# A change to a kernel

A Trainium2 kernel in Tile. Each change is traced through the code before it is run; then its result is given, and at the end why.

## The inputs

From the reference program:

~~~python
D_MODEL = 1024
BATCH = 1
SEQ = 1024
DEPTH = 1
GM_WIDTH = D_MODEL
GM_GROUPS = 8
GM_GROUP_DIM = GM_WIDTH // GM_GROUPS
GM_CHUNK = 128
SSM_D_INNER = 2 * D_MODEL
SSM_HEAD_DIM = 64
SSM_HEADS = SSM_D_INNER // SSM_HEAD_DIM
SSM_GROUPS = 8
SSM_HEADS_PER_GROUP = SSM_HEADS // SSM_GROUPS
SSM_STATE = 128
SSM_CONV = 4
SSM_CHUNK = 128
SSM_CONV_DIM = SSM_D_INNER + 2 * SSM_GROUPS * SSM_STATE
N_BRANCH = 2
SPLITS = (
    GM_WIDTH,
    2 * GM_WIDTH,
    3 * GM_WIDTH,
    3 * GM_WIDTH + SSM_D_INNER,
    3 * GM_WIDTH + SSM_D_INNER + SSM_CONV_DIM,
    3 * GM_WIDTH + SSM_D_INNER + SSM_CONV_DIM + SSM_HEADS,
    3 * GM_WIDTH + SSM_D_INNER + SSM_CONV_DIM + SSM_HEADS + D_MODEL,
)
N_IN = 3 * GM_WIDTH + SSM_D_INNER + SSM_CONV_DIM + SSM_HEADS + N_BRANCH * D_MODEL
EPS = 1e-6
kernel_name = "hybrid_gmlp_ssd_gated_merge"
_drawn_inputs = setup_inputs
def setup_inputs(seed: int = 0) -> dict:
    key = jax.random.key(seed)
    ks = jax.random.split(key, 24)
    nrm = jax.random.normal
    L, D = DEPTH, D_MODEL
    dt0 = jnp.exp(jax.random.uniform(ks[10], (L, SSM_HEADS), minval=np.log(1e-3), maxval=np.log(1e-1)))
    return {
        "x": nrm(ks[0], (BATCH, SEQ, D), jnp.float32),
        "c": nrm(ks[1], (BATCH, D), jnp.float32),
        "ada_w": nrm(ks[2], (L, D, 3 * D), jnp.float32) * D ** -0.5,
        "ada_b": 0.01 * nrm(ks[3], (L, 3 * D), jnp.float32),
        "norm_w": 1.0 + 0.1 * nrm(ks[4], (L, D), jnp.float32),
        "w_in": nrm(ks[5], (L, D, N_IN), jnp.float32) * D ** -0.5,
        "gm_ln_w": 1.0 + 0.1 * nrm(ks[6], (L, GM_WIDTH), jnp.float32),
        "gm_ln_b": 0.01 * nrm(ks[7], (L, GM_WIDTH), jnp.float32),
        "gm_ws": nrm(ks[8], (L, GM_GROUPS, GM_CHUNK, GM_CHUNK), jnp.float32) * GM_CHUNK ** -0.5,
        "gm_bs": 1.0 + 0.1 * nrm(ks[9], (L, GM_GROUPS, GM_CHUNK), jnp.float32),
        "conv_w": nrm(ks[11], (L, SSM_CONV, SSM_CONV_DIM), jnp.float32) * SSM_CONV ** -0.5,
        "conv_b": 0.01 * nrm(ks[12], (L, SSM_CONV_DIM), jnp.float32),
        "dt_bias": dt0 + jnp.log(-jnp.expm1(-dt0)),
        "a_log": jnp.log(jax.random.uniform(ks[13], (L, SSM_HEADS), minval=1.0, maxval=16.0)),
        "d_skip": 1.0 + 0.1 * nrm(ks[14], (L, SSM_HEADS), jnp.float32),
        "ssm_norm_w": 1.0 + 0.1 * nrm(ks[15], (L, SSM_D_INNER), jnp.float32),
        "w_proj_a": nrm(ks[16], (L, GM_WIDTH, D), jnp.float32) * GM_WIDTH ** -0.5,
        "w_proj_b": nrm(ks[17], (L, SSM_D_INNER, D), jnp.float32) * SSM_D_INNER ** -0.5,
        "w_out": nrm(ks[18], (L, D, D), jnp.float32) * D ** -0.5,
        "final_norm_w": 1.0 + 0.1 * nrm(ks[19], (D,), jnp.float32),
    }
def setup_inputs(seed=0):
    import zlib
    import numpy as np
    out = dict(_drawn_inputs(seed))
    spreads = {}
    factors = {'ada_b': 5.493,
     'gm_ln_w': 3.422,
     'gm_ln_b': 39.527,
     'conv_b': 24.003,
     'd_skip': 20.294,
     'gm_bs': 2.72}
    for name, (base, spread) in spreads.items():
        noise = np.random.default_rng([zlib.crc32(name.encode()), seed]).standard_normal(out[name].shape)
        drawn = base * np.exp(spread * noise) if base else spread * noise
        out[name] = __import__('jax').numpy.asarray(drawn.astype(out[name].dtype))
    for name, factor in factors.items():
        out[name] = (out[name] * factor).astype(out[name].dtype)
    return out
~~~

## The kernel

This version passes the check below. Parts that the changes do not touch are left out, as marked.

~~~python
from contextlib import ExitStack
import concourse.bass as bass
import concourse.tile as tile
from concourse import mybir
from concourse._compat import with_exitstack
from concourse.masks import make_identity
F32 = mybir.dt.float32
F32R = mybir.dt.float32r
I32 = mybir.dt.int32
AF = mybir.ActivationFunctionType
ALU = mybir.AluOpType
PSUM = bass.MemoryType.PSUM
DRAM = bass.MemoryType.DRAM
P = 128
D = 1024
S = 1024
KT = D // P
NCH = S // P
NG = 8
HPG = 4
NH = 32
HD = 64
EPS = 1e-6
COL_U, COL_V, COL_ZG = 0, 1024, 2048
COL_Z = 3072
COL_XBC = 5120
COL_DT = 9216
COL_GA, COL_GB = 9248, 10272
@with_exitstack
def hybrid_kernel(
    ctx: ExitStack,
    tc: tile.TileContext,
    x, c, ada_w, ada_b, norm_w, w_in, gm_ln_w, gm_ln_b, gm_ws, gm_bs, conv_w, conv_b,
    dt_bias, a_log, d_skip, ssm_norm_w, w_proj_a, w_proj_b, w_out, final_norm_w,
    out,
):
    nc = tc.nc
    V, A, G, PE = nc.vector, nc.scalar, nc.gpsimd, nc.tensor
    ctx.enter_context(nc.allow_non_contiguous_dma(reason="small parameter vectors"))
    x, out = x[0], out[0]
    ada_w, w_in, gm_ws, gm_bs = ada_w[0], w_in[0], gm_ws[0], gm_bs[0]
    w_proj_a, w_proj_b, w_out = w_proj_a[0], w_proj_b[0], w_out[0]
# ... lines 43 to 49 stand in the diff
    ya_d = [dt_([P, S], f"ya_d{g}") for g in range(NG)]
    mt_d = [dt_([P, S], f"mt_d{g}") for g in range(NG)]
    yb_d = [dt_([P, S], f"yb_d{n}") for n in range(2 * NG)]
    wo_d = [dt_([P, 7, 512], f"wo_d{k}") for k in range(4)]
    th_d = dt_([2 * D, S], "th_d")
    dt_d = dt_([P, 512], "dt_d")
    wb_d = [dram.tile([P, 5, 2, 512], F32, name=f"wb_d{k}", tag=f"wb_d{k}") for k in range(KT)]
    s_d = [dt_([P, 4, 6, 256], f"s_d{g}") for g in range(NG)]
    bt_d = [dt_([NCH, 4, 32, P], f"bt_d{g}") for g in range(NG)]
    const = ctx.enter_context(tc.tile_pool(name="const", bufs=1))
    def cst(shape, name, dt=F32):
        return const.tile(shape, dt, name=name, tag=name)
    edge = ctx.enter_context(tc.tile_pool(name="edge", bufs=1, side="right"))
    def edg(shape, name):
        return edge.tile(shape, F32, name=name, tag=name)
    pin = tc.keep_in_program_order
    def mm(acc, l, r, first=True, last=True):
        pin(PE.matmul(acc, l, r, start=first, stop=last))
    def tp(dst, src, idn):
        pin(PE.transpose(dst, src, idn))
    def f32(t):
        return t.bitcast(F32)
    def load(dst, src):
        pin(nc.sync.dma_start(dst, src))
    def store(dst, src):
        nc.scalar.dma_start(dst, src)
    ident = cst([P, P], "ident")
    make_identity(nc, ident)
    ones = cst([P, P], "ones")
    G.memset(ones, 1.0)
    tri = cst([P, P], "tri")
    G.affine_select(out=tri, in_=ones, compare_op=ALU.is_ge, fill=0.0, base=0,
                    pattern=[[1, P]], channel_multiplier=-1)
    nhalf = cst([P, NCH], "nhalf")
    V.memset(nhalf, -0.5)
    def rsqrt(dst, v, tmp):
        V.tensor_scalar(dst.bitcast(I32), v.bitcast(I32), -0.5, float(0x5F3759DF),
                        op0=ALU.mult, op1=ALU.add)
        for _ in range(3):
            V.tensor_mul(tmp, dst, dst)
            V.scalar_tensor_tensor(tmp, tmp, -0.5, v, op0=ALU.mult, op1=ALU.mult)
            V.scalar_tensor_tensor(dst, tmp, 1.5, dst, op0=ALU.add, op1=ALU.mult)
# ... lines 92 to 94 left out
    dtb = cst([P, NH], "dtb")
    abc = cst([P, NH], "abc")
    dskt = edg([P, 16], "dskt")
    dsk = cst([P, NH], "dsk")
    sc = edg([P, KT], "sc")
    dthq = cst([P, NCH * NH], "dthq")
    dde = cst([P, NCH * NH], "dde")
    nacs = cst([P, NCH * NH], "nacs")
    cd = cst([P, NCH * NH], "cd")
    ssq = cst([P, NG * NCH + 24], "ssq")
# ... lines 105 to 109 left out
    hpool = tc.tile_pool(name="hpool", bufs=1, reuse_waits="tile")
# ... lines 111 to 113 left out
    for nm in BN:
# ... lines 115 to 118 left out
    ps0 = tc.tile_pool(name="ps0", bufs=1, space=PSUM)
    psum0 = ps0.__enter__()
    def ax(name, tag="pm"):
        return psum0.tile([P, 512], F32, name=name, tag=tag, bufs=2 if tag == "px" else 1)
# ... lines 123 to 130 left out
    w4pool = tc.tile_pool(name="w4pool", bufs=1, side="right", reuse_waits="tile")
    w4p = w4pool.__enter__()
    w4 = [w4p, 6]
    def wide(name, dt=F32):
        return w4[0].tile([P, S], dt, name=name, tag="w4", bufs=w4[1])
    with tc.tile_pool(name="p0", bufs=1, reuse_waits="tile") as p0:
# ... lines 137 to 144 left out
        def aw_tile(n):
            return p0.tile([P, KT, 2, P], F32, name=f"aw{n}", tag="aw", bufs=2)
# ... lines 147 to 157 left out
        def load_pk():
            at = 0
            for src, n in [(c, 8), (norm_w, 8), (ada_b, 24)]:
                load(pk[at : at + n, :], src[0].rearrange("(r q) -> r q", q=P))
                at += n
        def load_aw(n):
# ... lines 164 to 166 left out
            for j in range(2):
                load(aw[n][:, :, j, :],
                     ada_w[:, j * D + k * P : j * D + (k + 1) * P].rearrange("(k p) c -> p k c", p=P))
        def load_w0(n):
            k = KS[n]
            raw = p0.tile([P, W0], F32, name=f"w0r{n}", tag="w0r", bufs=2)
            hi = p0.tile([P, W0], F32R, name=f"w0h{n}", tag="w0h", bufs=2)
            lo = p0.tile([P, W0], F32R, name=f"w0l{n}", tag="w0l", bufs=2)
            load(raw, w_in[k * P : (k + 1) * P, COL_GA : COL_GA + W0])
# ... lines 176 to 180 left out
        def load_x(ts):
            for t in ts:
                load(xt[t], x[t * P : (t + 1) * P, :])
# ... lines 184 to 190 left out
        wd = p0.tile([P, KT, NH], F32, name="wd", tag="wd")
        def late_loads():
            load(wd, w_in[:, COL_DT : COL_DT + NH].rearrange("(k p) c -> p k c", p=P))
        def warm(n):
            for _ in range(n):
                mm(pd[:, 0:P], ident, ones)
# ... lines 197 to 201 left out
        pin(V.scalar_tensor_tensor(sc, sc, 1.0, par[:, 0:8], op0=ALU.add, op1=ALU.mult))
        pin(V.tensor_scalar_mul(sc, sc, 0.5))
        pin(V.tensor_copy(scz[:, :, 0:1], sc.unsqueeze(2)))
        def matvec(n):
            pms[n] = pm = ax(f"pm{n}")
            for i in range(KT):
                q = i % 4
                mm(pm[32 * q : 32 * q + 32, 0:256], scz[:, i, :], aw[n][:, i].rearrange("p j c -> p (j c)"),
                   i < 4, i >= 4)
            row = p0.tile([P, 256], F32, name=f"row{n}", tag="row", bufs=2)
            pin(A.copy(row, pm[:, 0:256]))
            mds[n] = row
        def modulation_product(n):
            pm, row = pms[n], mds[n]
            for j in range(2):
                mm(pm[:, 256 + j : 257 + j], row[:, j * P : (j + 1) * P], ones[:, 0:1])
        def modulation(n):
            k, pm = KS[n], pms[n]
            md = p0.tile([P, 2], F32, name=f"md{n}", tag="md", bufs=3)
            pin(V.tensor_add(md[:, 0:1], pm[:, 256:257], par[:, 16 + k : 17 + k]))
            pin(V.scalar_tensor_tensor(md[:, 1:2], pm[:, 257:258], par[:, 24 + k : 25 + k], par[:, 8 + k : 9 + k],
                                       op0=ALU.add, op1=ALU.mult))
# ... lines 224 to 230 left out
        def rows_of_h(n, h):
            k, md, px = KS[n], mds[n], pxs[n, h]
            if k < 4 and h:
                b12 = wide(f"b12_{k}", F32R)
                hh, hl = b12[:, 0:512], b12[:, 512:1024]
            else:
                nm = ("b11" if k < 4 else ("b21", "b22")[h])
                hh, hl = bop[nm][0][k % 4], bop[nm][1][k % 4]
# ... lines 239 to 241 left out
            if n + h:
                for t in (hh, hf):
                    pin(A.activation(t, px, AF.Identity, scale=md[:, 1:2], bias=md[:, 0:1]))
            else:
                pin(V.tensor_scalar(hf, px, md[:, 1:2], md[:, 0:1], op0=ALU.mult, op1=ALU.add))
                pin(V.tensor_copy(hh, hf))
            pin(V.tensor_sub(hl, hf, f32(hh)))
            hhs[n, h] = (hh, hl)
# ... lines 250 to 259 left out
        def first_products(n):
            raw, wh, wl = wk[n]
            for h in halves(n):
                hh, hl = hhs[n, h]
                for lw, r in ((wh, hh), (wl, hh), (wh, hl)):
                    for i, c0 in enumerate((0, P)):
                        mm(accs[i][h], lw[:, c0 : c0 + P], r, n == 0 and lw is wh and r is hh,
                           n == KT - 1 and r is hl)
                        yield
        def dt_products(k):
            for q, (kk, h) in enumerate(((k, 0), (k + 4, 0), (k, 1), (k + 4, 1))):
                mm(pd[32 * q : 32 * q + 32, :], wd[:, kk, :], hfs[kk, h], k == 0, k == 3)
# ... lines 272 to 278 left out
        def factors(a, b):
            bs = slice(a, b)
            pin(V.tensor_scalar(sq0[:, bs], sq0[:, bs], 1.0 / D, EPS, op0=ALU.mult, op1=ALU.add))
            pin(G.tensor_tensor(rs[:, bs], sq0[:, bs], nhalf[:, bs], op=ALU.pow))
# ... lines 283 to 293 left out
        def square_v(t):
            pin(V.scalar_tensor_tensor(junk2, xt[t], 1.0, xt[t], op0=ALU.mult, op1=ALU.mult,
# ... lines 296 to 398 left out
    wpool = tc.tile_pool(name="wpool", bufs=1, reuse_waits="tile")
    wp = wpool.__enter__()
    wspool = tc.tile_pool(name="wspool", bufs=1, reuse_waits="tile")
    wsp = wspool.__enter__()
    gmpool = tc.tile_pool(name="gmpool", bufs=1, side="right", reuse_waits="tile")
    gm = gmpool.__enter__()
    gxpool = tc.tile_pool(name="gxpool", bufs=1, side="right", reuse_waits="tile")
    gx = gxpool.__enter__()
    def first_gate(i):
# ... lines 408 to 410 left out
        later(2 + i, store, th_d[i * P : (i + 1) * P, :], sg)
    def small_parameters():
        load(dtb, dt_bias.to_broadcast([P, NH]))
        load(abc, a_log.to_broadcast([P, NH]))
        load(dsk, d_skip.to_broadcast([P, NH]))
        pkb = wide("pkb").rearrange("p (i q) -> p i q", q=P)
        G.memset(pkb[:, 0], 0.0)
        at = 0
        for src, n in [(conv_b, 32), (ssm_norm_w, 16), (gm_ln_w, 8), (gm_ln_b, 8)]:
            load(pkb[at : at + n, 0], src[0].rearrange("(r q) -> r q", q=P))
            at += n
        load(pkb[:, 1], conv_w[0].rearrange("k (i q) -> (k i) q", q=P))
        later(4, small_parameters2, pkb)
    def small_parameters2(pkb):
# ... lines 425 to 429 left out
        for hh in range(2):
            part = slice(hh * HD, (hh + 1) * HD)
            V.tensor_copy(dskt[part, :], dsk.rearrange("p (i h) -> p i h", h=2)[part, :, hh])
    def first_dt():
        dtt = wide("dtt")[:, 0:512]
        pin(V.tensor_copy(dtt, pd))
        later(2, store, dt_d, dtt)
    def bank(name):
        if pairs_done:
            pairs_done.append(name)
            if len(pairs_done) % 4 == 2:
                return psum.tile([P, 512], F32, name=name, tag="px", bufs=2)
        return psum.tile([P, 512], F32, name=name, tag="bk", bufs=6)
# ... lines 443 to 452 left out
    def wt(name, tag, bufs, dt=F32R):
        return (wsp if tag == "ws" else wp).tile([P, 512], dt, name=name, tag=tag, bufs=bufs)
    def pair_weights(name, c1, c2):
        a = {}
        for nm, col, k0 in (("11", c1, 0), ("21", c2, 0), ("22", c2, 4), ("12", c1, 4)):
            a[nm] = t = wt(f"a{nm}{name}", "ws", 8, F32)
            load(t.rearrange("p (k c) -> p k c", k=4),
# ... lines 460 to 485 left out
    def pair(name, ops, done1, done2, after=None, whole=False):
        keep = pin if name in first_c1 and not p2r else lambda i: i
        after = after or (lambda n: None)
# ... lines 489 to 495 left out
        px = psum.tile([P, 512], F32, name=f"x{name}", tag="px", bufs=2)
# ... lines 497 to 500 left out
        py = bank(f"y{name}")
        product(py, ops["p5"], "t1")
        c2 = wide(f"c2{name}") if p2r else None
        p5 = c2[:, 512:1024] if p2r else gm.tile([P, 512], F32, name=f"p5{name}", tag="p5")
# ... lines 505 to 520 left out
        if p2r:
# ... lines 522 to 543 left out
    def dt_part1():
        dtt = wide("dtt2")
        load(dtt[:, 0:512], dt_d)
# ... lines 547 to 549 left out
    def dt_part1a(dtt, sm1, sm2):
        v3 = lambda t: t.rearrange("p (a b) -> p a b", a=NCH)
        bc = lambda t: t.unsqueeze(1).to_broadcast([P, NCH, NH])
        n = NCH * NH
        e, q, pl, dtr = (sm1[:, i] for i in range(4))
        dth, adt = sm2[:, 0], sm2[:, 1]
        pt = bank("pdtt")
# ... lines 557 to 559 left out
        pt4 = pt[:, 0:n].rearrange("p (h a c) -> p h a c", h=2, a=4)
        for a in range(4):
            mm(pt4[:, :, a, :], dtt[:, a * P : (a + 1) * P], dtt[:, 512:576])
        V.tensor_tensor(v3(dtr), v3(pt[:, 0:n]), bc(dtb), op=ALU.add)
        V.scalar_tensor_tensor(e, dtr, -1.0, dtr, op0=ALU.mult, op1=ALU.max)
        A.activation(e, e, AF.Exp, scale=-1.0)
        later(2, dt_part1b, e, q, pl, dtr, dth, adt)
    def dt_part1b(e, q, pl, dtr, dth, adt):
        V.tensor_scalar_add(q, e, 2.0)
        V.reciprocal(q, q)
        V.tensor_mul(e, e, q)
        V.tensor_mul(q, e, e)
        V.tensor_scalar_mul(pl, q, 1.0 / 19)
        later(2, dt_part1c, e, q, pl, dtr, dth, adt, (17, 15, 13, 11))
    def dt_part1c(e, q, pl, dtr, dth, adt, ms):
        for m in ms:
            V.scalar_tensor_tensor(pl, pl, 1.0 / m, q, op0=ALU.add, op1=ALU.mult)
        if ms[-1] == 11:
            later(2, dt_part1c, e, q, pl, dtr, dth, adt, (9, 7, 5, 3))
        else:
            later(2, dt_part1d, e, pl, dtr, dth, adt)
    def dt_part1d(e, pl, dtr, dth, adt):
        v3 = lambda t: t.rearrange("p (a b) -> p a b", a=NCH)
        bc = lambda t: t.unsqueeze(1).to_broadcast([P, NCH, NH])
        V.scalar_tensor_tensor(pl, pl, 1.0, e, op0=ALU.add, op1=ALU.mult)
        V.tensor_scalar(dtr, dtr, 0.0, 0.5, op0=ALU.max, op1=ALU.mult)
        V.tensor_add(dth, dtr, pl)
        pin(A.activation(abc, abc, AF.Exp))
        pin(V.tensor_scalar_mul(abc, abc, -2.0))
        V.tensor_mul(v3(adt), v3(dth), bc(abc))
        V.tensor_scalar_mul(dthq, dth, 2.0)
        later(8, dt_part2, dth, adt)
    def dt_part2(dth, adt):
        n = NCH * NH
        pa = bank("pacs")
        mm(pa[:, 0:n], tri, adt)
        mm(pa[:, n : 2 * n], ones, adt)
        V.tensor_scalar_mul(nacs, pa[:, 0:n], -1.0)
        A.activation(cd, pa[:, n : 2 * n], AF.Exp)
        V.tensor_add(dde, pa[:, n : 2 * n], nacs)
        A.activation(dde, dde, AF.Exp)
        V.tensor_mul(dde, dde, dthq)
        later(3, dt_part3)
    def dt_part3():
        act = wide("act")[0:NH, :]
        for q in range(2):
            pt = bank(f"pact{q}")
# ... lines 607 to 616 stand in the diff
        load(wsn, gm_ws.rearrange("g t s -> t g s"))
        G.affine_select(out=wsn, in_=wsn, compare_op=ALU.is_ge, fill=0.0, base=0,
                        pattern=[[0, NG], [-1, P]], channel_multiplier=1)
        later(4, mix_weights2, wsn)
    def mix_weights2(wsn):
        nonlocal wst
        wst = gx.tile([P, NG, P], F32, name="wst", tag="wst")
        for q in range(2):
            pw = bank(f"pw{q}")
            for i in range(4):
                tp(pw[:, i * P : (i + 1) * P], wsn[:, q * 4 + i, :], ident)
            V.tensor_copy(wst[:, q * 4 : q * 4 + 4, :], pw.rearrange("p (a b) -> p a b", a=4))
        later(3, mix_weights3)
    def parts_of(src, name):
        hi, lo, one = wide(f"{name}h", F32R), wide(f"{name}l", F32R), wide(f"{name}1", F32R)[:, 0:P]
        V.tensor_copy(one, ones)
        A.copy(hi, src)
        V.tensor_sub(lo, src, f32(hi))
        return one, hi, lo
    def mix_weights3():
        later(2, mix_weights4, *parts_of(wst.rearrange("p a b -> p (a b)"), "ws"))
    def mix_weights4(one, hi, lo):
        for q in range(2):
            pr = bank(f"prs{q}")
            for n, t in enumerate((hi, lo)):
                mm(pr, one, t[:, q * 512 : (q + 1) * 512], n == 0, n == 1)
            for i in range(4):
                g = q * 4 + i
                gs = slice(g * P, (g + 1) * P)
                V.scalar_tensor_tensor(bsb[:, gs], pr[:, i * P : (i + 1) * P], lnb[:, g : g + 1], bsb[:, gs],
                                       op0=ALU.mult, op1=ALU.add)
    gacc = [None]
    def gate_part(ks):
        if gacc[0] is None:
            gacc[0] = wide("gacc")
        for k in ks:
            w = wide(f"ag{k}")
            load(w, ada_w[k * P : (k + 1) * P, 2048:3072])
            if k == 0:
                V.tensor_scalar_mul(gacc[0], w, sc[:, k : k + 1])
            else:
                V.scalar_tensor_tensor(gacc[0], w, sc[:, k : k + 1], gacc[0], op0=ALU.mult, op1=ALU.add)
        if ks[-1] == KT - 1:
            gb = gm.tile([P, D], F32, name="gb", tag="bsb")
            load(gb, ada_b[:, 2048:3072].to_broadcast([P, D]))
# ... lines 662 to 664 left out
    def gate_part3(gb, one, hi, lo):
        for n in range(2):
            pg = bank(f"pg{n}")
            ns = slice(n * 512, (n + 1) * 512)
            for m, t in enumerate((hi, lo)):
                mm(pg, one, t[:, ns], m == 0, m == 1)
# ... lines 671 to 675 left out
    def gated_weights(gb, i):
# ... lines 677 to 680 left out
        for b, (r, c) in enumerate(((0, 1), (0, 0), (1, 0), (1, 1))):
            load(r4[:, b], w_out[(j + 4 * r) * P : (j + 4 * r + 1) * P, cols[c]])
# ... lines 683 to 696 left out
    def gated_store(i, t, a, b):
        j, q = divmod(i, 2)
        store(wo_d[j][:, a:b, q * 256 : (q + 1) * 256], t)
# ... lines 700 to 702 left out
    def wb_load(i):
        k, j = halves_b[i]
        wbr[i] = raw = pre.tile([P, 4, 2 * P], F32, name=f"wbr{i}", tag="wbr")
        for k0, t in ((k, raw[:, 0:4:3]), (k + KT, raw[:, 1:3])):
            load(t, w_proj_b[k0 * P : (k0 + 1) * P, :].rearrange("p (b j c) -> p j b c", b=2, j=2)[:, j])
# ... lines 708 to 711 left out
    def wb_low(i, hl, at, n, t):
        k, j = halves_b[i]
        V.tensor_sub(hl[:, :, 1], t, f32(hl[:, :, 0]))
        store(wb_d[k][:, at : at + n, :, j * 2 * P : (j + 1) * 2 * P], f32(hl))
# ... lines 716 to 727 left out
    def v_block():
# ... lines 729 to 733 left out
        def quadrant(nm, k):
            r, c = {"11": (0, 0), "21": (0, 1), "22": (4, 1), "12": (4, 0)}[nm]
            w = wt(f"av{nm}_{k}", "ws", 8, F32)
            load(w, w_in[(r + k) * P : (r + k + 1) * P, COL_V + c * 512 : COL_V + (c + 1) * 512])
# ... lines 738 to 778 left out
        ps = {"x": [psum.tile([P, 512], F32, name=f"vx{j}", tag="px", bufs=2) for j in range(2)]}
# ... lines 780 to 785 left out
        def finished(nm, i):
# ... lines 787 to 789 left out
            for j in range(2):
                V.bn_stats(bst[:, rows + j, c, :], w[:, j * 512 : (j + 1) * 512])
                store(v_d[4 * c : 4 * c + 4].rearrange("g p q -> p g q")[:, :, (rows + j) * P : (rows + j + 1) * P],
# ... lines 793 to 808 left out
        for u, (nm, k) in enumerate(units):
# ... lines 810 to 838 left out
    def v_stats():
# ... lines 840 to 843 left out
        V.scalar_tensor_tensor(vr[:, 2, :], mv[:, :, 0], -1.0, vr[:, 1, :], op0=ALU.mult, op1=ALU.mult)
    vns = {}
    def mix_load(g):
        vns[g] = vn = wide(f"vm{g}")
        load(vn, v_d[g])
# ... lines 849 to 851 left out
    def mix(g):
# ... lines 853 to 855 left out
        for q in range(2):
            pm = bank(f"mix{g}_{q}")
            for i in range(4):
                ch = 4 * q + i
                mm(pm[:, i * P : (i + 1) * P], vn[:, ch * P : (ch + 1) * P], wst[:, g, :])
            V.scalar_tensor_tensor(
                ya[:, q * 512 : (q + 1) * 512].rearrange("p (a b) -> p a b", a=4),
                pm.rearrange("p (a b) -> p a b", a=4), lnw[:, g : g + 1],
                bsb[:, gs].unsqueeze(1).to_broadcast([P, 4, P]), op0=ALU.mult, op1=ALU.add)
# ... lines 865 to 870 left out
    def u_done(g):
        def done(cu):
            A.activation(cu, cu, AF.Gelu_apprx_tanh)
            V.tensor_mul(cu, cu, vns[g])
            store(ya_d[g], cu)
        return done
    def conv_done(i, g, r):
        def done(cc):
            ac = wide(f"ac{i}")
            A.activation(ac, cc, AF.Identity, scale=conv_wt[:, 3, i : i + 1], bias=conv_bt[:, i : i + 1])
            for s in (1, 2, 3):
                V.scalar_tensor_tensor(ac[:, s:], cc[:, : S - s], conv_wt[:, 3 - s, i : i + 1], ac[:, s:],
                                       op0=ALU.mult, op1=ALU.add)
            A.activation(ac, ac, AF.Silu)
            store(s_d[g][:, :, r, :], ac.rearrange("p (s t) -> p s t", s=4))
# ... lines 886 to 888 left out
    def turned(g, cc, ac):
        V.transpose(cc, ac)
        for n in range(4):
            ns = slice(32 * n, 32 * n + 32)
            store(bt_d[g].rearrange("c b t n -> t (c b) n")[:, :, ns], cc[ns].rearrange("p (b n) -> p b n", n=32))
    def z_done(g, j):
        def done(cz):
            A.activation(cz, cz, AF.Silu)
            store(s_d[g][:, :, 4 + j, :], cz.rearrange("p (s t) -> p s t", s=4))
        return done
    def gate_done(i):
        def done(cg):
            A.activation(cg, cg, AF.Tanh, scale=0.5)
            store(th_d[i * P : (i + 1) * P, :], cg)
# ... lines 903 to 907 left out
    for g in range(NG):
# ... lines 909 to 911 left out
                      conv_done(2 * g, g, 2), conv_done(2 * g + 1, g, 3), None))
    light = []
    for g in range(NG):
        light.append((f"z{g}", COL_Z + 2 * g * P, COL_Z + (2 * g + 1) * P, z_done(g, 0), z_done(g, 1), None))
    gpairs = []
    for i in range(2, 16, 2):
        gpairs.append((f"g{i}", gcol(i), gcol(i + 1), gate_done(i), gate_done(i + 1), None))
    for g in range(NG):
        jobs.append(convs.pop(0))
        jobs.append((f"uz{g}", COL_ZG + g * P, COL_U + g * P, zg_done(g), u_done(g), g))
    light = [p for q in zip(light, gpairs[:5] + [None] * 3) for p in q if p]
    while convs:
        jobs.append(convs.pop(0))
        for _ in range(1 if len(convs) in (1, 4, 7) else 2):
            jobs.append(light.pop(0))
    tail = gpairs[5:]
    def fac(t, g, s):
        return t.rearrange("p (c h) -> p c h", h=NH)[:, 2 * s : 2 * s + 2, HPG * g : HPG * (g + 1)]
    NSET = 5
    nstep = [0]
    work, last, posts = [], {}, []
    def link(key, f):
        if key in last:
            with tc.issue_after(last[key]):
                i = f()
        else:
            i = f()
        last[key] = i.ins
        return i
    def beside_step():
        for w in work:
            if w[0] <= slot[0]:
                work.remove(w)
                w[1](*w[2:])
                return
    class Group:
        def __init__(self, g):
            self.g, self.pre, self.st, self.yz, self.y, self.bn = g, {}, None, {}, {}, {}
        def fetch(self, s):
            g, nm = self.g, f"{self.g}_{s}"
# ... lines 952 to 966 stand in the diff
            load(bn, bt_d[self.g][2 * s : 2 * s + 2].rearrange("c b t n -> (b t) c n"))
            self.bn[s] = bn.rearrange("p c n -> p (c n)")
        def mask(self, s):
# ... lines 970 to 985 stand in the diff
            sl, dcy, ea = self.pre[s]
# ... lines 987 to 999 stand in the diff
                                    fac(f, g, s).unsqueeze(3).to_broadcast([P, 2, HPG, HD]), op=ALU.mult))
                xs.append(t)
            self.pre[s] = (sl, dcy, self.bn.pop(s), xs[0], xs[1], ea)
        def front(self, s):
            g, nm = self.g, f"{self.g}_{s}"
            sl, dcy, bn, xd, xe, ea = self.pre[s]
            yi = bank(f"yi{nm}")
# ... lines 1007 to 1014 stand in the diff
            sp = bank(f"sp{nm}")
            two = s < NCH // 2 - 1
            self.sts = [self.st]
            for i in range(2 if two else 1):
                mm(sp[:, i * 256 : (i + 1) * 256], bn[:, i * P : (i + 1) * P], xe[:, i * 256 : (i + 1) * 256])
            self.add_state(s, 0, sp)
            if two:
                self.mul_state(s, 1)
            y1 = turn(y1_r, f"y1{nm}", F32).rearrange("p (j t) -> p j t", j=2)
            for j in range(2):
                link("V", lambda: V.scalar_tensor_tensor(y1[:, j], sl[:, 2 + j], dskt[:, 2 * g + j : 2 * g + j + 1],
                                           yi[:, j * 256 : (j + 1) * 256], op0=ALU.mult, op1=ALU.add))
            self.y[s] = y1
            if two:
                self.add_state(s, 1, sp)
        def mul_state(self, s, i):
            n = order.index((self.g, s))
            self.next = (st1[n % 2], st2[n % 3])[i]
            if self.st is not None:
                v3 = lambda t: t.rearrange("p (h w) -> p h w", h=HPG)
                link("G", lambda: G.tensor_mul(v3(self.next), v3(self.st),
                                 fac(cd, self.g, s)[:, i].unsqueeze(2).to_broadcast([P, HPG, HD])))
        def add_state(self, s, i, sp):
            if self.st is None:
                self.mul_state(s, i)
                link("V", lambda: V.tensor_copy(self.next, sp[:, 0:256]))
            else:
                link("V", lambda: V.tensor_add(self.next, self.next, sp[:, i * 256 : (i + 1) * 256]))
            self.st = self.next
            self.sts.append(self.st)
        def back(self, s):
            sl = self.pre[s][0]
            yn = bank(f"yn{self.g}_{s}")
            for i in range(2):
                if self.sts[i] is not None:
                    for j in range(2):
                        mm(yn[:, j * 256 + i * P : j * 256 + (i + 1) * P], self.sts[i][:, j * P : (j + 1) * P],
                           sl[:, 0, i * P : (i + 1) * P])
            self.evacuate(s, self.y.pop(s), yn)
            if s % 2:
                self.post(s // 2)
        def evacuate(self, s, y1, yn):
            g, nm = self.g, f"{self.g}_{s}"
            sl, ea = self.pre[s][0], self.pre[s][5]
# ... lines 1059 to 1068 stand in the diff
            g = self.g
            for j in range(2):
                store(yb_d[2 * g + j][:, q * 512 : (q + 1) * 512], self.yz[q][:, j])
            yz = self.yz[q]
            if g < NG - 2 or q == 0:
                later(8, self.squares, q, [yz[:, j] for j in range(2)])
            else:
                later(3, self.late_squares)
        def late_squares(self):
            self.late = [turn(r, f"lq{self.g}{j}", F32) for j, r in enumerate((ym_r, y1_r))]
            for j in range(2):
                link("A", lambda: A.activation(self.late[j], self.yz[1][:, j], AF.Square))
            later(1, self.late_sum)
        def late_sum(self):
            link("G", lambda: G.tensor_add(self.late[0], self.late[0], self.late[1]))
        def squares(self, q, sq):
            for j in range(2):
                link("A", lambda: A.activation(sq[j], sq[j], AF.Square))
            work.append((slot[0] + 3, self.sum, q, sq))
        def sum(self, q, sq):
            link("G", lambda: G.tensor_add(sq[0], sq[0], sq[1]))
            later(2, posts.append, (self, q, sq[:1]))
        def post2(self, q, sq):
            g = self.g
            late = g >= NG - 2 and q
            pq, row = rows_bank[0](f"pq{g}_{q}"), (cwt, tri)[g % 2]
            for i in range(4):
                mm(pq[32 * i : 32 * i + 32, 0:P], ones[:, 0:32], sq[0][:, i * P : (i + 1) * P])
            keep = pin if late else lambda i: i
            with tc.high_priority():
                keep(V.tensor_scalar(row, pq[:, 0:P], 1.0 / 256, EPS, op0=ALU.mult, op1=ALU.add))
            keep((nc.gpsimd if late else nc.scalar).dma_start(ms_d[g][:, q * 512 : (q + 1) * 512].rearrange("o (i p) -> (o i) p", p=P),
                                     row[0:P:32, :]))
            if q == 1 and not late:
                later(3, self.post3)
        def columns(self):
            return ssq[:, self.g * NCH : (self.g + 1) * NCH]
        def post3(self):
            load(self.columns(), ms_d[self.g].rearrange("o (p c) -> (o p) c", p=P))
            if self.g < NG - 2:
                work.append((slot[0] + 3, self.root))
        def root(self):
            f = lambda: G.tensor_tensor(self.columns(), self.columns(), nhalf, op=ALU.pow)
            if self.g < NG - 2:
                link("G", f)
                later(3, self.post4)
            else:
# ... lines 1116 to 1121 stand in the diff
    done_f, done_m, done_d, done_t = [0], [0], [0], [0]
    def fetch(n):
        while done_f[0] < min(n, len(order)):
            g, s = order[done_f[0]]
            groups[g].fetch(s)
            done_f[0] += 1
    def turned_b(n):
        while done_t[0] < min(n, len(order)):
            g, s = order[done_t[0]]
            groups[g].turned(s)
            done_t[0] += 1
    def masks(n):
        while done_m[0] < min(n, len(order)):
            g, s = order[done_m[0]]
            groups[g].mask(s)
            done_m[0] += 1
    def decays(n):
        while done_d[0] < min(n, len(order)):
            g, s = order[done_d[0]]
            groups[g].decay(s)
            done_d[0] += 1
    def start_ssd():
        fetch(2)
        turned_b(3)
        for n in range(2):
            later(3 + 5 * n, masks, n + 1)
            later(4 + 5 * n, decays, n + 1)
            g, s = order[n]
            later(13 + n, groups[g].prep, s)
    def stats():
        v_stats()
        mix_load(0)
    later(216, dt_part1)
    later(25, small_parameters)
    later(30, mix_weights)
    for k in range(KT):
        later(68 + 10 * k, gate_part, [k])
    yas, was, war, ya_raw, ya_tags = [], {}, {}, {}, {}
    room = [f"{nm}{v}{k}" for nm in BN for v in "hl" for k in range(4)]
    def take(name, tag=None, dt=F32R):
# ... lines 1162 to 1164 left out
    def turn(r, name, dt=F32R):
        tags, at = r
        at[0] += 1
        return take(name, tags[(at[0] - 1) % len(tags)], dt)
    def ya_load(k):
        ya_tags[k] = tags = [room.pop(0) for _ in range(4)]
        yh, yl = ([take(f"y{v}{k}{i}", tags[2 * n + i]) for i in range(2)] for n, v in enumerate("hl"))
        for i in range(2):
            load(f32(yl[i]), ya_d[k][:, i * 512 : (i + 1) * 512])
# ... lines 1174 to 1181 left out
    def wa_load(dd):
        war[dd] = []
        for i in range(2):
            wr = turn(war_r[0], f"wa{dd}_{i}", F32)
            load(wr.rearrange("p (k c) -> p k c", k=4),
                 w_proj_a[i * 512 : (i + 1) * 512, dd * P : (dd + 1) * P].rearrange("(k p) c -> p k c", p=P))
            war[dd].append(wr)
    def wa_block(dd):
        was[dd] = []
        for i, wr in enumerate(war.pop(dd)):
            wh, wl = turn(wah_r[0], f"wah{dd}_{i}"), turn(wal_r[0], f"wal{dd}_{i}")
# ... lines 1193 to 1222 left out
    p2r = ps1 = psum = None
    def open_banks():
        nonlocal ps1, psum
        ps0.__exit__(None, None, None)
        ps1 = tc.tile_pool(name="ps1", bufs=1, space=PSUM, reuse_waits="tile")
# ... lines 1228 to 1230 left out
    for n, (name, _, _, d1, d2, g) in enumerate(todo):
        if n == 0:
            later(5, stats)
        if n == NPRE:
            gxpool.__exit__(None, None, None)
            prepool = tc.tile_pool(name="prepool", bufs=1, side="right", reuse_waits="tile")
# ... lines 1237 to 1242 left out
        if n == len(jobs):
# ... lines 1244 to 1248 left out
            p2rpool = tc.tile_pool(name="p2r", bufs=1, side="right", reuse_waits="tile")
            p2r = p2rpool.__enter__()
            w4[:] = [p2r, 4]
# ... lines 1252 to 1254 left out
        if n + 2 == len(todo):
            wspool.__exit__(None, None, None)
            p2xpool = tc.tile_pool(name="p2x", bufs=1, side="right", reuse_waits="tile")
            p2x = p2xpool.__enter__()
            start_ssd()
        if g is not None:
            later(1 if g else 3, mix, g)
            if g + 1 < NG:
# ... lines 1263 to 1269 left out
    p2qpool = tc.tile_pool(name="p2q", bufs=1, side="right", reuse_waits="tile")
    p2q = p2qpool.__enter__()
    def proj_a():
        for dd in range(KT):
# ... lines 1274 to 1276 left out
            for h in range(2):
                th = turn(tha_r, f"tha{dd}_{h}", F32)
                load(th, th_d[dd * P : (dd + 1) * P, h * 512 : (h + 1) * 512])
                ths.append(th)
                pms.append(bank(f"pma{dd}_{h}"))
            for k in range(KT):
# ... lines 1283 to 1285 left out
                for n, (lw, r) in enumerate(((wh, yh), (wh, yl), (wl, yh))):
                    for h in range(2):
                        mm(pms[h], lw[:, ks], r[h], k + n == 0, k == KT - 1 and n == 2)
# ... lines 1289 to 1294 left out
            for h in range(2):
                keep(V.scalar_tensor_tensor(ths[h], ths[h], 1.0, pms[h], op0=ALU.add, op1=ALU.mult))
# ... lines 1297 to 1300 left out
    tha_r, ea_r, y1_r, ym_r = (ring(c) for c in (4, 3, 2, 2))
# ... lines 1302 to 1362 left out
    room.extend(ea_r[0] + [st_tag])
# ... lines 1364 to 1367 left out
    def big(name, dt=F32):
        pool, tag, b = ((p2r, "dcy", 2), (p2q, "dcy", 3), (p2q, "dcy", 3), (p2q, "dcy", 3), (p2r, "w4", 4),
                        (p2r, "w4", 4), (p2r, "dcy", 2), (p2r, "w4", 4), (p2r, "w4", 4))[big_r[0] % 9]
        big_r[0] += 1
        return pool.tile([P, S], dt, name=name, tag=tag, bufs=b)
# ... lines 1373 to 1381 left out
    def gate_slot(name):
        n_gate[0] += 1
        pool, tag, b = ((p2r, "ea", 2), (p2x, "xe", 3), (p2x, "xd", 3), (p2x, "xe", 3), (p2x, "xd", 3), (p2x, "xe", 3),
                        (p2x, "xd", 3), (p2r, "ea", 2))[n_gate[0] % 8]
        return pool.tile([P, 512], F32, name=name, tag=tag, bufs=b)
# ... lines 1387 to 1391 left out
    def y_load(n, h):
        hs = slice(h * 512, (h + 1) * 512)
        if n % 2 == 0:
            rbs[n // 2, h] = rb = turn(rb_r, f"rb{n}_{h}", F32)
            load(rb, rs_d[n // 2][:, hs].to_broadcast([P, 512]))
        yt[n, h] = t = slot_tile(f"yn{n}_{h}")
        load(t, yb_d[n][:, hs])
    def y_norm(n, h):
        t = yt[n, h]
        f = lambda: V.scalar_tensor_tensor(t, t, snw[:, n : n + 1], rbs[n // 2, h], op0=ALU.mult, op1=ALU.mult)
        if n < 4 and h == 0:
            link("V", f)
# ... lines 1404 to 1408 left out
    def loads(u):
        nm, k = units[u]
        if nm in fresh:
# ... lines 1412 to 1414 left out
        if nm in WB:
            load(f32(t), wb_d[k][:, WB[nm]])
        else:
            raws[u] = raw = gate_slot(f"{nm}r{k}") if nm == "p1" else slot_tile(f"{nm}r{k}")
            n = k if nm == "p1" else KT + k
            load(raw, w_proj_b[n * P : (n + 1) * P, 0:512])
    def operands(u):
        nm, k = units[u]
        if nm in fresh:
# ... lines 1424 to 1434 left out
        hi, lo = turn(bh_r, f"{nm}bh{k}"), turn(bl_r, f"{nm}bl{k}")
# ... lines 1436 to 1441 left out
        if nm not in WB:
# ... lines 1443 to 1445 left out
        if nm == "p5":
            give(f"yn{k}_1")
        elif nm == "p7":
            give(f"yn{k}_0")
        elif nm == "p2":
            give(f"p2r{k}")
            V.tensor_sub(b21, b21, b22)
            give(f"yn{KT + k}_1")
        elif nm == "p4":
            give(f"yn{KT + k}_0")
    def multiply(u, ps):
        nm, k = units[u]
# ... lines 1458 to 1465 left out
    def gate_load(b, h):
        hs = slice(h * 512, (h + 1) * 512)
        th, ma = gate_slot(f"tg{b}_{h}"), gate_slot(f"ma{b}_{h}")
        load(th, th_d[(KT + b) * P : (KT + b + 1) * P, hs])
        load(ma, mt_d[b][:, hs])
        gates[b, h] = th, ma
    places, m_sl = [], [(p2r, 2), (p2q, 3), (p2q, 3), (p2q, 3), (p2r, 2)]
    def place(name):
        if not places and m_sl:
            pool, b = m_sl.pop(0)
            t = pool.tile([P, 3, 512], F32R, name=f"m{name}", tag="sl", bufs=b)
# ... lines 1477 to 1486 left out
    def split(nm, j, last=True):
# ... lines 1488 to 1495 left out
    def merged(b, h, c, name):
# ... lines 1497 to 1499 left out
        V.scalar_tensor_tensor(dst, th, 1.0, acc, op0=ALU.add, op1=ALU.mult)
        V.tensor_add(dst, dst, ma)
        nm = (("a11", "a21"), ("a12", "a22"))[b // 4][h]
# ... lines 1503 to 1519 left out
    def wo_load(nm, j):
        wor[nm, j] = t = slot_tile(f"wl{nm}{j}", F32R)
        load(f32(t), wo_d[j][:, WO[nm]])
# ... lines 1523 to 1528 left out
    def row_load(t):
        rows[t] = big(f"r{t}")
        load(rows[t], x[t * P : (t + 1) * P, :])
# ... lines 1532 to 1551 left out
    ps3 = tc.tile_pool(name="ps3", bufs=1, space=PSUM, reuse_waits="tile")
# ... lines 1553 to 1558 left out
    for u, (nm, k) in enumerate(units):
# ... lines 1560 to 1568 left out
        if nm == "p1" and k == 2:
            for tags, _ in (y1_r, ym_r):
                room.extend(tags)
        if nm == "p1" and k in (1, 4):
            for late in groups[NG - 2 :]:
                late.post4() if k == 4 else late.post3()
            if k == 1:
                for late in groups[NG - 2 :]:
# ... lines 1577 to 1585 left out
        if nm in ("p7", "p2", "p4") and k % 2 == (nm != "p4"):
# ... lines 1587 to 1609 left out
    def inv_root(n, w):
        t, y, v = (dde[:, 8 * i + n : 8 * i + n + w] for i in range(3))
        V.tensor_add(t, part[:, n : n + w], part[:, 8 + n : 8 + n + w])
        V.tensor_scalar(t, t, 1.0 / D, EPS, op0=ALU.mult, op1=ALU.add)
        V.tensor_scalar(y.bitcast(I32), t.bitcast(I32), -0.5, float(0x5F3759DF), op0=ALU.mult, op1=ALU.add)
        V.tensor_scalar_mul(v, t, -0.5)
        for _ in range(3):
            V.tensor_mul(t, y, y)
            V.tensor_mul(t, t, v)
            V.scalar_tensor_tensor(y, t, 1.5, y, op0=ALU.add, op1=ALU.mult)
        return y
    def out_products(ps, nm, bn, j, t, cs, first):
        tsl = slice(t * P, (t + 1) * P)
        (ah, al), (bh, bl) = opa[nm, j], [p[0] for p in opb[bn, j]]
        for n, (a, b) in enumerate(((ah, bh), (ah, bl), (al, bh))):
            pin(PE.matmul(ps, a[:, tsl], b[:, cs], start=first and n + j == 0, stop=n == 2 and j == 3,
# ... lines 1626 to 1629 left out
    def collect(t, c, ps, done):
# ... lines 1631 to 1634 left out
        if done:
            A.activation(junk, r[:, cs], AF.Square, accum_out=part[:, 8 * c + t : 8 * c + t + 1])
            if c and t < 4:
                G.tensor_mul(r[:, cs], r[:, cs], fnw[:, cs])
    def finish(t, y):
        r = rows[t]
        if t < 4:
            pin(A.mul(r[:, 512:1024], r[:, 512:1024], y))
            pin(V.scalar_tensor_tensor(r[:, 0:512], r[:, 0:512], y, fnw[:, 0:512], op0=ALU.mult, op1=ALU.mult))
        else:
            V.scalar_tensor_tensor(r, r, y, fnw, op0=ALU.mult, op1=ALU.mult)
        nc.sync.dma_start(out[t * P : (t + 1) * P, :], r)
    def root(t):
        v, y = (dde[:, 8 * i + t : 8 * i + t + 1] for i in range(2))
        pin(V.tensor_add(v, part[:, t : t + 1], part[:, 8 + t : 9 + t]))
        pin(V.tensor_scalar(v, v, 1.0 / D, EPS, op0=ALU.mult, op1=ALU.add))
        pin(G.tensor_tensor(y, v, nhalf[:, 0:1], op=ALU.pow))
# ... lines 1652 to 1661 left out
    for nm, bn, pn, first, t0, c, done in PRODUCTS:
# ... lines 1663 to 1676 left out
        if nm == "a11":
# ... lines 1678 to 1682 left out
            for t in range(4):
                collect(t0 + t, c, ps[t], done)
            fnw = big("fnw")
            load(fnw, final_norm_w.unsqueeze(0).to_broadcast([P, D]))
# ... lines 1687 to 1689 left out
        for t in range(4):
# ... lines 1691 to 1694 left out
            collect(t0 + t, c, ps[t], done)
# ... lines 1696 to 1725 left out
    pin(G.tensor_mul(r[:, lo], r[:, lo], fnw[:, lo]))
# ... lines 1727 to 1730 left out
    pin(V.tensor_scalar(v, part[:, 3:4], dde[:, 33:34], 1.0 / D, op0=ALU.add, op1=ALU.mult))
    pin(G.tensor_tensor(y, v, nhalf[:, 0:1], op=ALU.pow))
    pin(A.mul(r[:, 512:1024], r[:, 512:1024], y))
    nc.scalar.dma_start(out[3 * P : 4 * P, 512:1024], r[:, 512:1024])
    pin(V.scalar_tensor_tensor(r[:, hi], r[:, hi], y, fnw[:, hi], op0=ALU.mult, op1=ALU.mult))
# ... lines 1736 to 1765 left out
~~~

## The check

Each version is built for the chip and then run in the instruction-level simulator with its race detector on. The run must end, and the outputs must be finite and agree with the reference within bounds. A version can fail by a data race, a semaphore race, a deadlock, NaN or inf, wrong values, a read of memory that it has not written, or a refusal by the build. The simulator fills memory that was never written with NaN and refuses most reads of bytes that still belong to an earlier tile. Tile gives a tile its slot at its first write; tiles of one tag take their slots in the order in which the code first writes them, while other ready work may be reordered; a deadlock over slots is found when the kernel is built.

## Change 1, to the kernel above

~~~diff
--- before.py
+++ after.py
@@ -43,7 +43,7 @@
     dram = ctx.enter_context(tc.tile_pool(name="dram", bufs=1, space=DRAM))
     def dt_(shape, name):
         return dram.tile(shape, F32, name=name, tag=name)
-    acs_d = dt_([NG, 4, HPG, 256], "acs_d")
+    acs_d = dt_([NG, 4, 2, HPG, P], "acs_d")
     rs_d = [dt_([1, S], f"rs_d{g}") for g in range(NG)]
     ms_d = [dt_([1, S], f"ms_d{g}") for g in range(NG)]
     v_d = dt_([NG, P, NCH * P], "v_d")
@@ -607,10 +607,12 @@
             for i in range(4):
                 ch = q * 4 + i
                 tp(pt[0:NH, i * P : (i + 1) * P], nacs[:, ch * NH : (ch + 1) * NH], ident)
-            V.tensor_scalar_mul(act[:, q * 512 : (q + 1) * 512], pt[0:NH, :], -1.0)
+            for s in range(2 * q, 2 * q + 2):
+                V.tensor_scalar_mul(act[:, s * 256 : (s + 1) * 256].rearrange("p (u i l) -> p u i l", u=2, i=2),
+                                    pt[0:NH, s % 2 * 256 : (s % 2 + 1) * 256].rearrange("p (i u l) -> p u i l", u=2, i=2), -1.0)
         for g in range(NG):
-            store(acs_d[g].rearrange("s h t -> h s t"),
-                  act[HPG * g : HPG * (g + 1), :].rearrange("h (s t) -> h s t", s=4))
+            store(acs_d[g].rearrange("s u h t -> h (s u) t"),
+                  act[HPG * g : HPG * (g + 1), :].rearrange("h (s t) -> h s t", s=8))
     def mix_weights():
         load(bsb, gm_bs.rearrange("g t -> (g t)").unsqueeze(0).to_broadcast([P, D]))
         wsn = wide("wsn").rearrange("p (g s) -> p g s", g=NG)
@@ -952,15 +954,21 @@
             n = nstep[0] % NSET
             nstep[0] += 1
             pool, b = (p2r, 2) if n < 2 else (p2q, NSET - 2)
-            dcy = pool.tile([P, HPG, 2, P], F32, name=f"dcy{nm}", tag="dcy", bufs=b)
-            load(dcy.rearrange("p h i l -> p (h i l)"),
-                 acs_d[g, s].rearrange("h t -> (h t)").unsqueeze(0).to_broadcast([P, HPG * 256]))
+            if n not in dcys:
+                dcys[n] = pool.tile([P, 2, HPG, 2, HD], F32, name=f"dcy{n}", tag="dcy", bufs=b)
+                G.memset(dcys[n][HD:P, 0], 0.0)
+            dcy = dcys[n]
+            load(dcy[0:HD].rearrange("p u h i l -> p (u h i l)"),
+                 acs_d[g, s].rearrange("u h t -> (u h t)").unsqueeze(0).to_broadcast([HD, HPG * 256]))
+            load(dcy[HD:P, 1].rearrange("p h i l -> p (h i l)"),
+                 acs_d[g, s, 1].rearrange("h t -> (h t)").unsqueeze(0).to_broadcast([HD, HPG * P]))
             sl = pool.tile([P, 6, 256], F32, name=f"sl{nm}", tag="sl", bufs=b)
             load(sl, s_d[g][:, s])
             if n < 2:
-                ea = p2r.tile([P, 2, 256], F32, name=f"ea{nm}", tag="ea", bufs=2)
+                ea = p2r.tile([P, 512], F32, name=f"ea{nm}", tag="ea", bufs=2)
             else:
-                ea = turn(ea_r, f"ea{nm}", F32).rearrange("p (j t) -> p j t", j=2)
+                ea = turn(ea_r, f"ea{nm}", F32)
+            ea = ea.rearrange("p (u j t) -> p u j t", u=2, j=2)
             self.pre[s] = (sl, dcy, ea)
         def turned(self, s):
             bn = p2x.tile([P, 2, P], F32, name=f"bn{self.g}_{s}", tag="bn", bufs=3)
@@ -970,16 +978,16 @@
             sl, dcy, ea = self.pre[s]
             for hh in range(2):
                 link("A", lambda: A.activation(ea[hh * HD : (hh + 1) * HD],
-                                               dcy.rearrange("p (j e) i l -> p e j (i l)", e=2)[hh * HD : (hh + 1) * HD, hh],
+                                               dcy.rearrange("p u (j e) i l -> p e u j (i l)", e=2)[0:HD, hh],
                                                AF.Exp))
-            d8 = dcy.rearrange("p h i l -> p (h i) l")
+            d8 = dcy.rearrange("p u h i l -> p u (h i) l")
             link("G", lambda: G.affine_select(out=d8, in_=d8, compare_op=ALU.is_ge, fill=-1e30, base=0,
-                                pattern=[[0, 2 * HPG], [1, P]], channel_multiplier=-1))
+                                pattern=[[HD, 2], [0, 2 * HPG], [1, HD]], channel_multiplier=-1))
         def decay(self, s):
             dcy, sub = self.pre[s][1], fac(nacs, self.g, s)
             for i in range(2):
                 for h in range(HPG):
-                    link("A", lambda: A.activation(dcy[:, h, i, :], dcy[:, h, i, :], AF.Exp,
+                    link("A", lambda: A.activation(dcy[:, :, h, i, :], dcy[:, :, h, i, :], AF.Exp,
                                                    bias=sub[:, i, h : h + 1]))
         def prep(self, s):
             g, nm = self.g, f"{self.g}_{s}"
@@ -987,13 +995,15 @@
             px, pc = bank(f"px{nm}"), bank(f"pc{nm}")
             for i in range(2):
                 tsl = slice(i * P, (i + 1) * P)
-                mm(pc[:, i * P : (i + 1) * P], sl[:, 1, tsl], sl[:, 0, tsl])
+                mm(pc[:, 0:256].rearrange("p (u i l) -> p i u l", u=2, i=2)[:, i], sl[:, 1, tsl],
+                   sl[:, 0, tsl].rearrange("p (u l) -> p u l", u=2))
                 tp(px[:, i * 256 : i * 256 + P], sl[:, 2, tsl], ident)
                 tp(px[:, i * 256 + P : i * 256 + 256], sl[:, 3, tsl], ident)
             x4 = px.rearrange("p (i h w) -> p i h w", i=2, h=HPG)
             xs = []
-            d3 = dcy.rearrange("p h i l -> p h (i l)")
-            link("V", lambda: V.tensor_tensor(d3, d3, pc[:, 0:256].unsqueeze(1).to_broadcast([P, HPG, 256]), op=ALU.mult))
+            d3 = dcy.rearrange("p u h i l -> p u h (i l)")
+            link("V", lambda: V.tensor_tensor(d3, d3, pc[:, 0:256].rearrange("p (u t) -> p u t", u=2).unsqueeze(2).to_broadcast(
+                [P, 2, HPG, P]), op=ALU.mult))
             for v, f in (("xd", dthq), ("xe", dde)):
                 t = p2x.tile([P, 512], F32, name=f"{v}{nm}", tag=v, bufs=3)
                 link("V", lambda: V.tensor_tensor(t.rearrange("p (i h w) -> p i h w", i=2, h=HPG), x4,
@@ -1007,8 +1017,8 @@
             for i in range(2):
                 for h in range(HPG):
                     j, hh = h // 2, h % 2
-                    mm(yi[hh * HD : (hh + 1) * HD, j * 256 + i * P : j * 256 + (i + 1) * P],
-                       xd[:, i * 256 + h * HD : i * 256 + (h + 1) * HD], dcy[:, h, i, :])
+                    mm(yi[hh * HD : (hh + 1) * HD, j * 256 + i * P : j * 256 + (i + 1) * P].rearrange("p (u l) -> p u l", u=2),
+                       xd[:, i * 256 + h * HD : i * 256 + (h + 1) * HD], dcy[:, :, h, i, :])
             while posts:
                 p, q, sq = posts.pop(0)
                 p.post2(q, sq)
@@ -1059,10 +1069,12 @@
             if s % 2 == 0:
                 self.yz[s // 2] = p2r.tile([P, 2, 512], F32, name=f"yz{nm}", tag="w4", bufs=4)
             yz = self.yz[s // 2][:, :, (s % 2) * 256 : (s % 2 + 1) * 256]
-            m = turn(ym_r, f"ym{nm}", F32).rearrange("p (j t) -> p j t", j=2)
+            m = turn(ym_r, f"ym{nm}", F32)
             t0 = 0 if s else P
-            link("V", lambda: V.tensor_tensor(m[:, :, t0:], yn.rearrange("p (j l) -> p j l", j=2)[:, :, t0:], ea[:, :, t0:],
-                                op=ALU.mult))
+            cuts = lambda t: t.rearrange("p (n u l) -> p u n l", u=2, l=HD)[:, :, (0 if s else 1) : 4 : (1 if s else 2)]
+            eau = ea.rearrange("p u j (i l) -> p u (j i) l", i=2)[:, :, (0 if s else 1) : 4 : (1 if s else 2)]
+            link("V", lambda: V.tensor_tensor(cuts(m), cuts(yn), eau, op=ALU.mult))
+            m = m.rearrange("p (j t) -> p j t", j=2)
             link("G", lambda: G.tensor_add(y1[:, :, t0:], y1[:, :, t0:], m[:, :, t0:]))
             link("G", lambda: G.tensor_mul(yz, y1, sl[:, 4:6]))
         def post(self, q):
@@ -1116,6 +1128,7 @@
                 f()
         def post4(self):
             store(rs_d[self.g].rearrange("o (p c) -> (o p) c", p=P), self.columns())
+    dcys = {}
     groups = [Group(g) for g in range(NG)]
     rows_bank = [bank]
     order = [(2 * r + j, s) for r in range(NG // 2) for s in range(4) for j in range(2)]
~~~

### Trace

1. Hunks in order.
- `acs_d` becomes `[NG, 4, 2, HPG, P]`, the same 8192·4 elements reordered by token half `u`.
- `dt_part3`: two `tensor_scalar_mul` per bank with permuted views; the store uses `(s u)`.
- `fetch`: `dcy` becomes one persistent tile per set `n` (`dcys`), with a memset of `[HD:P, 0]` and two partial loads; `ea` is viewed as `u j t`.
- `mask`: the Exp input now comes from partitions `0:HD` for both `hh`; the `affine_select` pattern has three dims.
- `decay`, `prep`, `front`: new views; the matmul output into `pc` is strided.
- `evacuate`: `cuts` and `eau` views.
- `dcys = {}`.

2. `dt_part3` layout. `pt` holds chunk `q*4+i` at columns `i*128`. Step s covers chunks 2s and 2s+1. For q=0, s=1, columns 256:512 hold chunks 2 and 3. For q=1, s=2, `s % 2 = 0` gives columns 0:256, chunks 4 and 5. For s=3 the columns are 256:512, chunks 6 and 7. The source `(i u l)` has l=64 and the destination is `(u i l)`, so `act` columns are s·256 + u·128 + i·64 + l. Each operand has three free dims, and PSUM is read as fp32 by VectorE.

3. The store views `act` as `h (s=8) t=128`, index s·2+u. `acs_d[g]` is `s u h t`, with strides 1024, 512, 128 and 1, so `(s u)` merges with step 512. Therefore `acs_d[g,s,u,h,i*64+l]` is the cumulative sum of head 4g+h, chunk 2s+i, token u·64+l. All of `acs_d` is written.

4. Loads in `fetch`. `dcy` is `p u h i l`, 2·4·2·64 = 1024 floats, the old 4 KiB slot size. Load one fills partitions 0:64 with `(u h t)`, 1024 values, matching step 3. Load two fills partitions 64:128 at u=1 with 512 values from `acs_d[g, s, 1]`. The remaining block, partitions 64:128 at u=0, is written by `G.memset(dcys[n][HD:P, 0], 0.0)` once per tile. GpSimd writes SBUF here, starting at partition 64, with 512 contiguous floats.

5. Is that block valid on first use? `affine_select` reads all of `d8`, and the memset has written the block under the same tile name. The affine value is 64·u + l − p. For u=0 and p≥64 it is at most 63−64 = −1, so every element is replaced by −1e30. For u=1, p=100, l=40 the value is 4 and the element is kept: token 104 ≥ source 100. This is the old causal mask, token − p ≥ 0.

6. Is it valid on reuse? Sets run n = 0,1,2,3,4,0,… over 32 steps; step 5 reuses `dcys[0]`, and step 31 uses set 1. After a use the block holds exp(−1e30 + bias) = 0, times `pc`, so ±0, which is finite. The next `mask` refills it with −1e30. The other three quarters are reloaded each time, so no stale value survives.

7. Slots. Tag `dcy` has 2 slots in `p2r` (n=0,1) and 3 in `p2q` (n=2,3,4), which is exactly one per persistent tile. `start_ssd` calls `fetch(2)` before `p2q` is opened, and these are n=0 and 1 in `p2r`. The later `big` tiles take `(p2r, "dcy", 2)` and `(p2q, "dcy", 3)` slots and wait for release, which now comes at the last `front` of each set, steps 27 to 31. The users shown are `row_load` and `fnw`, whose code stands after the scan. The call sites of `row_load` are left out. Before the change the last five tiles held the same slots until the same `front` calls, so a `big` tile written after the scan meets the same waits.

8. Does persistence change the meaning of program order? Earlier, a fetch traced too early made a new tile that waited for a slot. Now a `fetch` of step m+5 traced before `front` of step m would overwrite live data and give wrong values. The driving loop (lines 1302 to 1362) is left out. The printed evidence is `link` chains on A, G and V, pinned loads, and `ea = turn(ea_r, …)` with a ring of 3 taken inside the same `fetch`. `ea` is read in `evacuate`, later than `front`. `sl` is also read up to `evacuate`, with 2 and 3 slots, and `NSET = 5` equals that slot total. A schedule with at most five sets live traces `fetch(m+5)` after `back(m)`, hence after `front(m)`. This is consistent with the printed lines but is not proven by them.

9. Ordering on reuse. The loads into `dcy` follow the matmul reads in `front(m)` as a write after read on one tile, tracked by Tile. The two loads name disjoint partitions, and the memset is disjoint from both loads. The memset is not in the `link("G")` chain, but it has no input. `affine_select` depends on it through the tile's bytes.

10. `ea` activation. Input `p e u j (i l)`, taken at `[0:HD, hh]`, has shape [64, 2, 2, 128], with h = 2j+e. The output `ea[hh*64:…]` has shape [64, u, j, t=128]. For hh=1 the input starts at partition 0 and the output at 64. Is the shift legal? Each operand has its own start address and the instruction carries one channel count, as the Trainium skill, "SBUF — State Buffer", describes the encoding; both take 64 partitions from dim 0, starting at quadrant boundaries. The start-partition refusal that the Trainium skill states for other cases concerns the SBUF inputs of VectorE instructions. Whether the builder checks more for ScalarE, the Trainium skill does not say. The rows are broadcast copies, so the values match, and both reads precede the in-place select as write after read.

11. `decay`: `dcy[:, :, h, i, :]` is [128, 2, 64], with the per-partition bias unchanged. All 8 (h, i) pairs cover the tile.

12. `prep`. The output for i=0 is columns 0:64 and 128:192; for i=1 it is 64:128 and 192:256, all in one bank. Each matmul has `start=True, stop=True`. The Trainium skill, "PSUM — Partial Sum Buffer", states that a first matmul clears bits and not data, so the i=0 result survives the i=1 matmul. Moving `[u, l]` matches output `[u, l]`. The `pc` layout `u (i l)`, broadcast over h, matches `d3` as `u h (i l)`, with three free dims.

13. `front`. The moving operand [128, u (step 512), l] gives tokens u·64+l, written to a contiguous 128-column block. `yi` keeps its old layout.

14. `evacuate`. `cuts` has n = 2j+i over columns j·256 + i·128 + u·64 + l. `eau` merges `(j i)`: j has step 128, i has step 64, so the merge is valid. For s=0 the slice `1:4:2` picks n=1,3, that is i=1, columns 128:256 and 384:512. These are the columns `back` writes when `sts[0]` is None, and the columns `m[:, :, t0:]` reads with t0=128. For s>0 all four are taken. Only one input is in PSUM. `ea` slot sizes stay at 2 KiB.

15. Weighing. Layouts agree at each producer and consumer, and sizes are unchanged. The riskiest new access is the full-tile read of `dcy` by `affine_select`, closed by `G.memset(dcys[n][HD:P, 0], 0.0)` and by the negative affine value of step 5. Remaining risks, in order of meeting, are a build refusal of the shifted activation or the strided matmul output, a slot wait with `big`, and the unseen fetch distance. None follows from the printed lines. The forecast is a pass.

Verdict before the run: it passes the check (chance of passing: 77 in 100).

### Result

The version passed the check. It also gave the right result on a Trainium2 chip.

## Why change 1 passed

A near version read memory that it had not written, or went out of bounds:

~~~text
RuntimeError: Attempt to read data for sbuf tensor dcy0_0_7955 (id: 1335) accessed memory that's potentially conflicting with
  - ac15_7661 (line 135, id: 1284)
~~~

From that version to this one:

~~~diff
--- before.py
+++ after.py
@@ -955,5 +955,8 @@
             nstep[0] += 1
             pool, b = (p2r, 2) if n < 2 else (p2q, NSET - 2)
-            dcy = pool.tile([P, 2, HPG, 2, HD], F32, name=f"dcy{nm}", tag="dcy", bufs=b)
+            if n not in dcys:
+                dcys[n] = pool.tile([P, 2, HPG, 2, HD], F32, name=f"dcy{n}", tag="dcy", bufs=b)
+                G.memset(dcys[n][HD:P, 0], 0.0)
+            dcy = dcys[n]
             load(dcy[0:HD].rearrange("p u h i l -> p (u h i l)"),
                  acs_d[g, s].rearrange("u h t -> (u h t)").unsqueeze(0).to_broadcast([HD, HPG * 256]))
@@ -1126,4 +1129,5 @@
         def post4(self):
             store(rs_d[self.g].rearrange("o (p c) -> (o p) c", p=P), self.columns())
+    dcys = {}
     groups = [Group(g) for g in range(NG)]
     rows_bank = [bank]
~~~

The new loads in `fetch` fill only three quarters of `dcy`: `dcy[0:HD]` whole and `dcy[HD:P, 1]`. The block `[HD:P, 0]`, 64 partitions by 4·2·64 = 512 floats, gets no load, yet `G.affine_select(out=d8, in_=d8, ...)` reads the whole tile. The deciding rule is the check's: the simulator refuses a read of bytes that still belong to an earlier tile, even where the select replaces every value (64·u + l − p is at most −1 there).

The near version took a fresh tile on every fetch, `name=f"dcy{nm}"`, with no memset. Its message names a read of `dcy0_0_7955`, the first such tile, conflicting with `ac15_7661`, an earlier tile whose bytes likely lay in the unloaded block. The reading instruction is not named; it is likely the select, since the Exp reads before it take only partitions `0:HD`.

`G.memset(dcys[n][HD:P, 0], 0.0)` writes that block under the tile's own name. `if n not in dcys:` with `dcys = {}` keeps one tile per set, so five memsets serve all 32 steps; on reuse the block holds finite zeros and is refilled with −1e30. The kernel before the change was protected by its single load over all `P` partitions. No chip run of the near version is shown.

The trace in hindsight. The forecast was right. Steps 4 to 6 decided it: they found the unloaded block and the memset closing it, the line the near version lacked.

Step 1's count, "the same 8192·4 elements", holds: 8·4·2·4·128 = 32768; recomputed strides, columns and set numbers also hold.

Steps 7 and 8 rested on left-out lines (the `row_load` call sites, the driving loop); step 10 rested on unknown builder checks. The pass settles the slot wait with `big`, the fetch distance, the partition-shifted activation and the strided `pc` output; the chip run gave the right result with the last two.

To carry over. When a change narrows the loads that fill a tile while a later instruction such as an in-place `affine_select` still reads the whole tile, check that every unloaded block is written under that same tile's name before the first read, even where the values are discarded.
